# A change to a kernel

A Trainium2 kernel in raw Bass. Each change is traced through the code before it is run; then its result is given, and at the end why.

## The inputs

From the reference program:

~~~python
D_MODEL = 2048
BATCH = 1
SEQ = 256
DEPTH = 1
GRID_W = 64
WIN_H = 8
WIN_W = 16
Q_BLOCK = 128
HEAD_DIM = 128
NA_WIDTH = D_MODEL // 2
NA_HEADS = NA_WIDTH // HEAD_DIM
SSM_WIDTH = D_MODEL // 4
SSM_CH = 16
SSM_GROUPS = SSM_WIDTH // SSM_CH
SSM_STATE = 64
MEM_WIDTH = D_MODEL // 4
MEM_HEADS = 4
MEM_HEAD_DIM = MEM_WIDTH // MEM_HEADS
N_MEM = 256
MIX_WIDTH = NA_WIDTH + SSM_WIDTH + MEM_WIDTH
IN_WIDTH = 3 * NA_WIDTH + SSM_WIDTH + MEM_WIDTH
D_FF = 4 * D_MODEL
EPS = 1e-6
DT_MIN = 1e-3
DT_MAX = 1e-1
LAM_RE_MAX = -1e-4
_first_inputs = first_inputs
_narrow_inputs = first_inputs
HEAD_DIM_2 = 64
GROUP_HEADS = 8
GROUP_WIDTH = GROUP_HEADS * HEAD_DIM_2
N_GROUPS = 4
MIX_WIDTH_2 = N_GROUPS * GROUP_WIDTH
D_FF_2 = 4 * D_MODEL
NEG_INF = -1e30
BIG = 1e9
MLA_Q_RANK = 384
MLA_KV_RANK = 128
MLA_NOPE = 64
MLA_ROPE = 32
MLA_V = HEAD_DIM_2
ROPE_THETA = 10000.0
NSA_KV_HEADS = 2
NSA_KV_WIDTH = NSA_KV_HEADS * HEAD_DIM_2
NSA_CMP_LEN = 32
NSA_CMP_STRIDE = 16
NSA_TOP_N = 8
def setup_inputs(seed=0):
    out = dict(first_inputs(seed))
    for name, value in second_inputs(seed + 1).items():
        if name != "x":
            out[name + "_2"] = value
    return out
def setup_inputs(seed=0):
    import zlib
    import numpy as np
    out = dict(_drawn_inputs(seed))
    spreads = {}
    factors = {'ssm_lam_re': 64.0,
     'b_glu': 3.181,
     'mla_q_norm_2': 8.0,
     'mla_kv_norm_2': 3.906,
     'fox_b_f_2': 23.344,
     'nsa_cmp_pos_2': 3.379,
     'swa_sinks_2': 8.0,
     'ssm_b_re': 3.49,
     'ssm_b_im': 3.377,
     'ssm_c_re': 3.415,
     'ssm_c_im': 3.537}
    for name, (base, spread) in spreads.items():
        noise = np.random.default_rng([zlib.crc32(name.encode()), seed]).standard_normal(out[name].shape)
        drawn = base * np.exp(spread * noise) if base else spread * noise
        out[name] = __import__('jax').numpy.asarray(drawn.astype(out[name].dtype))
    for name, factor in factors.items():
        out[name] = (out[name] * factor).astype(out[name].dtype)
    return out
~~~

## The kernel

This version passes the check below. Parts that the changes do not touch are left out, as marked.

~~~python
import concourse.bass as bass
from concourse import mybir
from contextlib import ExitStack
import numpy as np
S = 256
P = 128
TT = S // P
D = 2048
KT = D // P
DFF = 4 * D
FT = DFF // P
EPS = 1e-6
# ... lines 13 to 31 left out
SPLIT = 2
SLOT = 2048
HALF = SLOT // 2
# ... lines 35 to 39 left out
for _n, _w in GAINS:
    GCOL[_n] = sum(w for n, w in GAINS if n in GCOL)
NG = sum(w for _, w in GAINS)
STREAM = [("memk", 4, True, 1), ("memv", 4, True, 1), ("u", 4, False, 1)]
STREAM += [(g, 4, False, 1) for g in ("q0", "k0", "qm")]
STREAM += [("q1", 4, True, 1), ("k1", 4, True, 1), ("glu", 1, False, 1), ("v0", 4, True, 1), ("v1", 4, True, 1), ("wout1", 16, True, 0), ("ff1_1", 64, True, 16), ("ff2_1", 64, True, 0)]
STREAM += [("mla_c", 4, True, 0), ("small", 2, True, 0), ("nk", 4, True, 0), ("uqa", 1, False, 0), ("uqb", 1, False, 0),
           ("nv", 4, True, 0), ("ukv", 1, False, 0), ("cmpk", 1, False, 0), ("cmpv", 1, False, 0), ("nq", 4, True, 0),
           ("sq", 4, True, 0), ("fq", 4, True, 0), ("fk", 4, True, 0), ("fva", 2, True, 0), ("fvb", 2, True, 0),
           ("wout2", 16, True, 0), ("ff1_2", 64, True, 16), ("ff2_2", 64, True, 0)]
SLOT0 = {n: sum(x[1] for x in STREAM[:i]) for i, (n, *_) in enumerate(STREAM)}
SPLIT0 = {n: sum(x[1] for x in STREAM[:i] if x[2]) for i, (n, *_) in enumerate(STREAM)}
ACC0 = {n: sum(x[3] for x in STREAM[:i]) for i, (n, *_) in enumerate(STREAM)}
SPLIT_OF = {}
for _n, _k, _s, _ in STREAM:
    for _j in range(_k if _s else 0):
        SPLIT_OF[SLOT0[_n] + _j] = SPLIT0[_n] + _j
# ... lines 57 to 95 left out
class Marks:
    def __init__(self, eng, sem, book):
        self.eng, self.sem, self.book, self.n = eng, sem, book, 0
    def did(self, ins, *name):
        ins.then_inc(self.sem, 1)
# ... lines 101 to 103 left out
    def own(self):
        self.eng.wait_ge(self.sem, self.n)
def program(nc, A, out, seen, book):
# ... lines 107 to 111 left out
    with ctx:
        def sem(name):
            return ctx.enter_context(nc.semaphore(name))
        def place(name, a, cols, dt=f32):
            return nc.alloc_sbuf_tensor_at(name, [P, cols], dt, offset=16512 + 4 * a)[:, :]
        def over(name, a, cols):
            return place(name, a, cols, mybir.dt.float32r)
        ring = place("raw_weights", 0, RING * SLOT)
        wh_t, wl_t = over("w_high", 8192, SPLIT * SLOT), over("w_low", 12288, SPLIT * SLOT)
        scratch = place("scratch", 8192, 2 * SPLIT * SLOT)
        xs_t, meml_t = over("x_split", 16384, 2 * KT * S), over("mem_low", 20480, KT * S)
        xn_t, xl_f = place("x_over_high", 16384, KT * S), place("x_over_low", 20480, KT * S)
        xres_t, mix_t = place("residual", 24576, KT * S), place("mixed", 28672, KT * S)
        mixh_t = over("mem_high", 28672, KT * S)
        region = place("region", 32768, 18784)
        ident, ones, gains = place("ident", 51552, P), place("ones", 51680, S), place("gains", 51936, NG)
        rinv, st = place("rinv", 52120, 4 * S), place("small_stats", 53144, 40)
# ... lines 129 to 148 left out
        bbarE, cdE = tiles(place("x_behind", 22528, 2048), 0, 16, P), R(16640, 64, 32)
# ... lines 150 to 153 left out
        angle = [tuple(tiles(scratch, 6144 + 1024 * b + 512 * i, 4, HT) for i in range(2)) for b in range(2)]
        same_step = mix_t[:, 2048 - 256:2048].rearrange("p (i c) -> p i c", c=32)
        rotated = [tuple(R(4096 + 512 * i, 4, HT) for i in range(4)),
# ... lines 157 to 164 left out
        pair_x = [tuple(xs_t[:, 1024 * b + 512 * i:1024 * b + 512 * i + 512] for i in range(2)) for b in range(2)]
# ... lines 166 to 168 left out
        sums_w = {n: (t[:, 1792:3328], t13_low, t[:, 3328:3840]) for n, t in (("ff2_1", mixh_t), ("ff2_2", xres_over))}
        sums_x = {n: (t[:, 0:896], t[:, 896:1792]) for n, t in (("ff2_1", mixh_t), ("ff2_2", xres_over))}
        sums_at = [(rinv, place("sums", 22528, 1024)), (region[:, 16384:17408], region[:, 17408:18432])]
# ... lines 172 to 213 left out
        pe_done, act_done, dve_done, pool_done = sem("pe_done"), sem("act_done"), sem("dve_done"), sem("pool_done")
        slot_loaded = [sem(f"slot{i}_loaded") for i in range(RING)]
        rounded = sem("rounded")
        split_ready = sem("split_ready")
        split_used = sem("split_used")
        acc_freed = sem("acc_freed")
        half_done = sem("half_done")
        hidden_low, hidden_ready = sem("hidden_low"), sem("hidden_ready")
        half0_loaded, quarter_loaded = sem("half0_loaded"), sem("quarter_loaded")
        quarter_rounded, quarter_ready = sem("quarter_rounded"), sem("quarter_ready")
        mem_first = sem("mem_first_tiles_loaded")
        gains_loaded, ident_loaded = sem("gains_loaded"), sem("ident_loaded")
        mem_loaded, x_loaded = [sem(f"mem{c}_loaded") for c in range(4)], sem("x_loaded")
        ssm_loaded, na_loaded = sem("ssm_loaded"), sem("na_loaded")
        blk2_loaded, t5_in, t5_out, t5_loaded = sem("blk2_loaded"), sem("t5_in"), sem("t5_out"), sem("t5_loaded")
        out_written = sem("out_written")
# ... lines 230 to 248 left out
        def wait_piece(eng, product, t, c):
# ... lines 250 to 253 left out
            else:
                eng.wait_ge(split_used, SPLIT0[product] + SLOTS[product])
# ... lines 256 to 263 left out
        def unit(qs, ks, bias, scale, v, mix_tile, base, hd, probs, probTs, nkeys=S, sink=None, gate=None,
                 extra=None, first=True, last=True):
# ... lines 266 to 280 left out
        def duo(heads, q, k, scale, v, outs, biases=None, sink=False, gate=None, extra=False, nkeys=S):
            return dict(heads=heads, q=[q(h) for h in heads], k=[k(h) for h in heads], scale=scale, v=v, outs=outs,
# ... lines 283 to 350 left out
        for g, j in WOVEN_SLOTS:
            TICKS[g, j] = list(range(TAIL0, TAIL0 + WOVEN[g][j]))
            TAIL0 += WOVEN[g][j]
        DONE_BY = {"fq": "sq", "fk": "fq", "fva": "fk", "fvb": "fva"}
        BODY = 8
# ... lines 356 to 362 stand in the diff
        HIDDEN_OF = {"ff2_1": 0, "ff2_2": FT // 4}
        def plain_count(h, r):
# ... lines 365 to 370 stand in the diff
            return hid_f[:, 512 * r + a:512 * r + a + width]
        def scratch_of(h, r):
            return sums_at[1 if (h, r) == (0, SUMMED[0]) else 0]
        def ring_slot(n):
            return ring[:, (n % RING) * SLOT:(n % RING + 1) * SLOT]
        def split_slot(t, k):
            return t[:, (k % SPLIT) * SLOT:(k % SPLIT + 1) * SLOT]
# ... lines 378 to 382 left out
        def _(sp):
            state = {"n": 0}
            def load(src, cols=SLOT):
                n = state["n"]
                if n >= RING:
                    if n - RING in SPLIT_OF:
                        sp.wait_ge(split_ready, 2 * (SPLIT_OF[n - RING] + 1))
                    else:
                        sp.wait_ge(pe_done, at("slot", n - RING))
                dst = ring_slot(n)[:, 0:cols]
# ... lines 393 to 401 left out
            def up(name, w):
                for j in range(BODY):
                    load(rows(w, 512 * (j // 4), 512, SK * (j % 4)))
                n0, k0 = SLOT0[name], SPLIT0[name]
                with sp.Fori(1, FF1_ITERS) as i:
                    for j in range(BODY):
                        sp.wait_ge(split_ready, i * (2 * BODY) + 2 * (k0 + j - RING + 1))
                        kt0 = SK * (j % 4)
                        src = w[kt0 * P:(kt0 + SK) * P, bass.ds(i * 1024 + 512 * (j // 4), 512)]
                        sp.dma_start(ring_slot(n0 + j).rearrange("p (k c) -> p k c", k=SK),
                                     src.rearrange("(k p) c -> p k c", p=P)).then_inc(slot_loaded[(n0 + j) % RING], 16)
                state["n"] = n0 + BODY * FF1_ITERS
            def down(name, w):
                for j in range(BODY):
                    load(rows(w, 0, 1024, 2 * j, 2))
                n0, k0 = SLOT0[name], SPLIT0[name]
                for lo, hi, back, c0 in ((1, FF2_ITERS // 2, 0, 0), (FF2_ITERS // 2, FF2_ITERS, DFF, 1024)):
                    with sp.Fori(lo, hi) as i:
                        for j in range(BODY):
                            sp.wait_ge(split_ready, i * (2 * BODY) + 2 * (k0 + j - RING + 1))
                            src = w[bass.ds(i * (2 * BODY * P) + (2 * P * j - back), 2 * P), c0:c0 + 1024]
                            sp.dma_start(ring_slot(n0 + j).rearrange("p (k c) -> p k c", k=2),
                                         src.rearrange("(k p) c -> p k c", p=P)).then_inc(slot_loaded[(n0 + j) % RING], 16)
                state["n"] = n0 + BODY * FF2_ITERS
            w = A["w_mem_kv"]
            sp.dma_start(ring_slot(0)[:, 0:512], w[0:P, 0:512]).then_inc(quarter_loaded, 16)
            sp.dma_start(mem_f[:, 0:2], A["memT"][:, 0:2]).then_inc(mem_first, 16)
            sp.dma_start(ring_slot(0)[:, 512:1024], w[P:2 * P, 0:512]).then_inc(half0_loaded, 16)
            sp.dma_start(mem_f[:, 2:4], A["memT"][:, 2:4]).then_inc(mem_loaded[0], 16)
            sp.dma_start(ring_slot(0)[:, SLOT // 2:SLOT].rearrange("p (k c) -> p k c", k=2), rows(w, 0, 512, 2, 2)).then_inc(slot_loaded[0], 16)
            state["n"] += 1
            for c in range(1, 4):
                sp.dma_start(mem_f[:, 4 * c:4 * c + 4], A["memT"][:, 4 * c:4 * c + 4]).then_inc(mem_loaded[c], 16)
                load(rows(w, 0, 512, SK * c))
            sp.dma_start(xres[:, :, :], A["xT"]).then_inc(x_loaded, 16)
            load(rows(w, 512, 512, 0))
            sp.dma_start(rinv[:, S:S + 96], A["ssm_p"]).then_inc(ssm_loaded, 16)
            sp.dma_start(bd, A["ssm_b"]).then_inc(ssm_loaded, 16)
            load(rows(w, 512, 512, SK))
            sp.dma_start(cd, A["ssm_c"]).then_inc(ssm_loaded, 16)
            sp.dma_start(iota, A["iota"]).then_inc(ssm_loaded, 16)
            for c in range(2, 4):
                load(rows(w, 512, 512, SK * c))
            w = A["w_in"]
            for c0 in (3072, 0, 1024, 3584, 512, 1536):
                group(w, c0)
            load(rows(A["w_glu"], 0, 512, 0))
            for c0 in (2048, 2560):
                group(w, c0)
            for c0 in (0, D // 2):
                for a in (8, 10):
                    load(rows(A["w_out"], c0, D // 2, a, 2))
            for kt in (*range(12, 16), *range(0, 4)):
                load(A["w_out"][P * kt:P * kt + P, :])
            sp.wait_ge(dve_done, at("scaled", U1 - 1))
            sp.dma_start(xres[:, :, :], A["xT"]).then_inc(x_loaded, 16)
            for kt in range(4, 8):
                load(A["w_out"][P * kt:P * kt + P, :])
            up("ff1_1", A["w_ff1"])
            down("ff2_1", A["w_ff2"])
            w = A["w_in_2"]
# ... lines 463 to 466 left out
            sp.dma_start(region[:, 10240:10784], A["block2"][:, 0:544]).then_inc(blk2_loaded, 16)
            sp.dma_start(region[:, 10784:10880], A["block2"][:, 1056:1152]).then_inc(blk2_loaded, 16)
            sp.dma_start(mix_t[:, 1024:1536], A["block2"][:, 544:1056]).then_inc(blk2_loaded, 16)
            sp.dma_start(mix_t[:, 3328:3584], A["cmp_w2"]).then_inc(blk2_loaded, 16)
            sp.dma_start(mix_t[:, 3584:3648], A["cmp_pos"]).then_inc(blk2_loaded, 16)
            group(w, 2560)
            for j in range(2):
                load(rows(A["w_uq"], 384 * j, 384, 0, 3), 3 * 384)
            group(w, 3072, 384)
            load(A["w_ukv"], 1024)
            for j in range(2):
                load(A["cmp_w1"][j])
# ... lines 479 to 483 left out
            for c0 in (0, D // 2):
                for a in (0, 2):
                    load(rows(A["w_out_2"], c0, D // 2, a, 2))
            for kt in (*range(8, 16), *range(4, 8)):
                load(A["w_out_2"][P * kt:P * kt + P, :])
            up("ff1_2", A["w_up_2"])
            down("ff2_2", A["w_down_2"])
# ... lines 491 to 493 left out
                else:
                    sp.wait_ge(dve_done, at("final", "out", t, c))
                r = slice(P * t, P * t + P)
                sp.dma_start(out[:, 4 * c:4 * c + 4, r], xn[:, 4 * c:4 * c + 4, r]).then_inc(out_written, 16)
            sp.wait_ge(out_written, len(OUT_ORDER) * 16)
# ... lines 499 to 504 stand in the diff
        TURN_AFTER = 0
        BU_AFTER = {2 + PERIOD * i: i for i in range(CHUNKS)}
        Y_AFTER = {**{11 + PERIOD * i: i for i in range(CHUNKS - 2)}, 49: CHUNKS - 2, 58: CHUNKS - 1}
        UNITS_AFTER = {70 + 4 * i: i for i in range(11)}
        GLU_AFTER, SSM_SUM_AFTER, MEM_SUM_AFTER = 79, 98, 103
        @block.tensor
        def _(pe):
            m = Marks(pe, pe_done, book)
            state = {"n": 0}
            def take():
# ... lines 515 to 517 left out
                return n, ring_slot(n)
# ... lines 519 to 562 left out
            def group3(name, norm_name, h, l, form="wide", width=512, sk=SK, after=None):
                acc_free(name)
                cols = width // P
                for j in range(KT // sk):
                    k = SPLIT_OF[SLOT0[name] + j]
                    wh, wl = (split_slot(t, k)[:, 0:sk * width].rearrange("p (k c) -> p k c", k=sk) for t in (wh_t, wl_t))
                    for q in range(sk):
# ... lines 570 to 574 left out
                        elif name == "memk" and kt == 1:
                            pe.wait_ge(split_ready, 1)
                        elif q % (sk // 2) == 0:
                            pe.wait_ge(split_ready, 2 * k + 1 + q // (sk // 2))
# ... lines 579 to 584 left out
            def split_group(name, form="wide", between=None):
                acc_free(name)
                for j in range(KT // SK):
                    k = SPLIT_OF[SLOT0[name] + j]
                    state["n"] += 1
                    if name == "q1":
                        pe.wait_ge(dve_done, at("x", "low", j))
                    wh, wl = (split_slot(t, k).rearrange("p (k c) -> p k c", k=SK) for t in (wh_t, wl_t))
                    for q in range(SK):
                        kt = SK * j + q
                        if q % (SK // 2) == 0:
                            pe.wait_ge(split_ready, 2 * k + 1 + q // (SK // 2))
# ... lines 597 to 613 left out
            def up(name, norm_name, product, scaled_by=None, between=None):
                k0, a0 = SPLIT0[name], ACC0[name]
# ... lines 616 to 619 left out
                def low(g, w, kt):
# ... lines 621 to 624 left out
                def body(i, first=False):
                    if first:
                        first_columns(product, scaled_by)
                    for j in range(BODY):
# ... lines 629 to 631 left out
                        pe.wait_ge(split_ready, i * (2 * BODY) + 2 * k + (1 if first and j < 4 else 2))
                        wh, wl = (split_slot(t, k).rearrange("p (k c) -> p k c", k=SK) for t in (wh_t, wl_t))
                        for q in range(SK):
                            kt = SK * (j % 4) + q
                            if first and j < 4 and q == SK // 2:
                                pe.wait_ge(split_ready, 2 * k + 2)
# ... lines 638 to 651 left out
                            if first and j < 4:
                                last = low(g, wl[:, q], kt)
                        if not (first and j < 4):
                            for q in range(SK):
                                last = low(g, wl[:, q], SK * (j % 4) + q)
# ... lines 657 to 664 left out
            def down(name):
                k0, a0 = SPLIT0[name], ACC0[name]
                th, t13_low, t2_low = sums_w[name]
                sh, sl = sums_x[name]
                def plain(h, r, banks=(0, 1, 2, 3)):
                    n, k = plain_count(h, r), k0 + PAIRS * h + r
                    x_high, x_low = pair_x[n % 2]
                    wh, wl = split_slot(wh_t, k0 + n), split_slot(wl_t, k0 + n)
# ... lines 673 to 678 stand in the diff
                        t, o = b // 2, ps[:, 4 + b, :]
                        if (h, r) == (1, 0):
                            pe.wait_ge(dve_done, at(name, "kept", b))
                        for q in range(2):
                            x, c = slice(256 * q + P * t, 256 * q + P * t + P), slice(1024 * q + 512 * (b % 2), 1024 * q + 512 * (b % 2) + 512)
# ... lines 684 to 686 left out
                        if r == PAIRS - 1 and b < 3:
# ... lines 688 to 690 left out
                def summed(h, r):
                    k, s = k0 + PAIRS * h + r, SUMMED0[name] + summed_count(h, r)
                    def product(bank, x, wh, wl, c, d=None):
                        x, o, d = slice(P * x, P * x + P), ps[:, bank, :], c if d is None else d
                        c, d = slice(512 * c, 512 * c + 512), slice(512 * d, 512 * d + 512)
                        begin = r == SUMMED[0] and bank < 4
# ... lines 697 to 699 left out
                    if (h, r) == (0, SUMMED[0]):
                        pe.wait_ge(acc_freed, a0)
                    elif r == SUMMED[0]:
                        pe.wait_ge(dve_done, at(name, "combined", 1))
                    pe.wait_ge(sums_ready, 3 * s + 2)
                    pe.wait_ge(split_ready, 2 * k + 1)
# ... lines 706 to 710 left out
                    pe.wait_ge(split_ready, 2 * k + 2)
# ... lines 712 to 714 left out
                for h in range(2):
                    crossed = PAIRS - 2 if (name, h) == ("ff2_2", 1) else PAIRS
                    for r in range(crossed):
                        if r in SUMMED:
# ... lines 719 to 721 left out
                    for banks in ((0, 1, 2), (3,)):
                        for r in range(crossed, PAIRS):
                            plain(h, r, banks)
                state["n"] += 2 * PAIRS
            def token_sum(name, sq):
# ... lines 727 to 729 left out
                m.did(last, name, "sum")
# ... lines 731 to 881 left out
            def left_half(k, n, pos, first):
                pe.wait_ge(split_ready, 2 * k + n + 1)
# ... lines 884 to 888 left out
            def first_rows(k, order, free, between):
                for i, t in enumerate(order):
                    pe.wait_ge(*free[t])
                    for n in range(2):
                        if i == 0:
                            pe.wait_ge(split_ready, 2 * k + n + 1)
# ... lines 895 to 901 left out
            def right_halves(k, pos, first, before=()):
                pe.wait_ge(split_ready, 2 * k + 2)
# ... lines 904 to 913 left out
            def full_rows(name, norm_name):
                for j in range(4, 2 * BODY):
                    k = SPLIT0[name] + j
                    pe.wait_ge(dve_done, at(norm_name, "out", j // 4))
                    pe.wait_ge(split_ready, 2 * k + 2)
# ... lines 919 to 1057 left out
            def dense(name, form="wide", width=512, sk=SK, after=None):
# ... lines 1059 to 1063 left out
                for j in range(KT // sk):
                    k = SPLIT_OF[SLOT0[name] + j]
                    wh, wl = (split_slot(t, k)[:, 0:sk * width].rearrange("p (k c) -> p k c", k=sk) for t in (wh_t, wl_t))
                    for q in range(sk):
                        kt = sk * j + q
                        if q % (sk // 2) == 0:
                            pe.wait_ge(split_ready, 2 * k + 1 + q // (sk // 2))
# ... lines 1071 to 1221 left out
        def _(act):
# ... lines 1223 to 1275 left out
            def half_rows(name, product, scale=None):
# ... lines 1277 to 1279 left out
                act.wait_ge(split_used, SPLIT0[product] + SLOTS[product])
                m.did(nc.scalar.activation(ytok[:, 1, RIGHT], half_rows_ps(product, 1, True), ACT.Copy,
                                           scale=1.0 if scale is None else scale[:, 1:2]), name, "rows_a")
            def round_slot(name, j, i=0, cols=SLOT):
                n, k = SLOT0[name] + j, SPLIT0[name] + j
                act.wait_ge(slot_loaded[n % RING], i * (16 * BODY // RING) + 16 * (n // RING + 1))
                if k >= SPLIT:
                    act.wait_ge(split_used, i * BODY + (k - SPLIT + 1))
                for h in range(2):
                    r = slice(cols // 2 * h, cols // 2 * (h + 1))
                    nc.scalar.activation(split_slot(wh_t, k)[:, r], ring_slot(n)[:, r], ACT.Copy).then_inc(rounded, 1)
            def round_part(name, j, h):
                n, k = SLOT0[name] + j, SPLIT0[name] + j
                act.wait_ge(slot_loaded[n % RING], 16 * (n // RING + 1))
                if k >= SPLIT:
                    act.wait_ge(split_used, k - SPLIT + 1)
                r = slice(SLOT // 2 * h, SLOT // 2 * (h + 1))
                nc.scalar.activation(split_slot(wh_t, k)[:, r], ring_slot(n)[:, r], ACT.Copy).then_inc(rounded, 1)
# ... lines 1298 to 1314 left out
            def evac_hidden(name, g, i=0):
                act.wait_ge(split_used, i * BODY + (SPLIT0[name] + 4 * (g + 1)))
# ... lines 1317 to 1332 left out
            def final_left(t):
                act.wait_ge(chunk_ready, PLAIN0["ff2_2"] + plain_count(1, 29))
# ... lines 1335 to 1340 left out
            def final_root(t):
                v = var[:, t:t + 1]
                act.wait_ge(dve_done, at("final", "rec", t))
                m.did(nc.scalar.activation(v, v, ACT.Sqrt, scale=float(D)), "final", "root", t)
                m.own()
                for c in (1, 3):
                    y = ytok[:, t, 512 * c:512 * c + 512]
                    m.did(nc.scalar.activation(y, y, ACT.Copy, scale=v), "final", "row", t, c)
            def final_out(t, c):
                act.wait_ge(pe_done, at("final", "turned", t, c))
                for k in range(4):
                    m.did(nc.scalar.activation(xn[:, 4 * c + k, P * t:P * t + P], turned_bank(t, c)[:, k], ACT.Copy,
                                               scale=gain("final", 4 * c + k)), "final", "out", t, c)
# ... lines 1354 to 1368 left out
            def plain(name, h, r):
                n, k, c = SLOT0[name] + PAIRS * h + r, SPLIT0[name] + plain_count(h, r), plain_count(h, r)
                if h == 0:
                    act.wait_ge(hidden_ready, HIDDEN_OF[name] + r // 2 + 1)
                act.wait_ge(split_used, SPLIT0[name] + (slot_before(c - 2, PLAIN) + 1 if c >= 2 else c - 1))
                act.wait_ge(gains_loaded, 16)
                nc.scalar.activation(pair_x[c % 2][0], pair_of(r), ACT.Copy).then_inc(chunk_rounded, 1)
                act.wait_ge(slot_loaded[n % RING], 16 * (n // RING + 1))
# ... lines 1377 to 1382 stand in the diff
                sums_a, sums_b = scratch_of(h, r)
                th, sh = sums_w[name][0], sums_x[name][0]
                if h == 0:
                    act.wait_ge(hidden_ready, HIDDEN_OF[name] + r // 2 + 1)
                if c:
                    act.wait_ge(quad_used, s)
                else:
                    act.wait_ge(split_used, SPLIT0[name])
# ... lines 1391 to 1394 left out
                for half_ in range(2):
                    a = slice(SLOT // 2 * half_, SLOT // 2 * (half_ + 1))
                    nc.scalar.activation(quad_high[:, a], w[:, a], ACT.Copy).then_inc(rounded, 1)
                if c:
                    act.wait_ge(split_used, SPLIT0[name] + slot_before(c - 1, SUMMED) + 1)
# ... lines 1400 to 1402 left out
            def first_product(name, passes):
                act.wait_ge(split_used, SPLIT0[name] + PAIRS * (passes - 1) + SUMMED[-1] + 1)
                act.wait_ge(t5_out, 16)
                if (name, passes) == ("ff2_2", 2):
# ... lines 1407 to 1409 left out
            def down(name, pending, between=None, home_done=None):
                for h in range(2):
                    for r in range(PAIRS):
                        if r in SUMMED:
# ... lines 1414 to 1418 left out
                        if (h, r) == (1, PAIRS // 2) and between is not None:
                            between()
                        if (h, r) in ((1, PAIRS - 4), (1, PAIRS - 3)) and home_done is not None:
                            home_done(r - (PAIRS - 4))
                        if r == PAIRS - 3:
                            first_product(name, h + 1)
            def home_row(name, t):
                act.wait_ge(dve_done, at("ff2_1", "kept", 3))
                act.wait_ge(chunk_ready, PLAIN0["ff2_1"] + plain_count(1, 25))
# ... lines 1428 to 1457 left out
            def round_half(name, j, h):
                n, k = SLOT0[name] + j, SPLIT0[name] + j
                if h == 0:
                    act.wait_ge(slot_loaded[n % RING], 16 * (n // RING + 1))
                    act.wait_ge(split_used, k - SPLIT + 1)
                r = slice(HALF * h, HALF * (h + 1))
                nc.scalar.activation(split_slot(wh_t, k)[:, r], ring_slot(n)[:, r], ACT.Copy).then_inc(rounded, 1)
# ... lines 1465 to 1500 left out
            act.dma_start(gains[:, :], A["gains"]).then_inc(gains_loaded, 16)
            act.dma_start(ident[:, :], A["ident"]).then_inc(ident_loaded, 16)
# ... lines 1503 to 1509 left out
            for c in range(4):
                for half in range(2):
                    if (c, half) == (0, 0):
                        act.wait_ge(quarter_loaded, 16)
                        nc.scalar.activation(wh_t[:, 0:512], ring[:, 0:512], ACT.Copy).then_inc(quarter_rounded, 1)
                        mem_high(c, half)
                        act.wait_ge(half0_loaded, 16)
                        nc.scalar.activation(wh_t[:, 512:1024], ring[:, 512:1024], ACT.Copy).then_inc(rounded, 1)
# ... lines 1518 to 1575 left out
            def na_loads():
                act.wait_ge(dve_done, at("x", "out"))
                act.wait_ge(dve_done, at("cd_stepped"))
                act.dma_start(na_mask, A["na_mask"]).then_inc(na_loaded, 16)
# ... lines 1580 to 1671 left out
            act.wait_ge(split_used, SPLIT0["v1"] + 2)
# ... lines 1673 to 1695 left out
            act.dma_start(hot, A["t5"][:, 0:512]).then_inc(t5_in, 16)
            act.dma_start(rel[0:BUCKETS], A["rel"]).then_inc(t5_in, 16)
            act.dma_start(t5mask, A["t5"][:, 512:1024]).then_inc(t5_in, 16)
# ... lines 1699 to 1788 left out
            for (g, j), (nxt, q) in zip(WOVEN_SLOTS, AHEAD):
                ticks = TICKS[g, j]
                for c, p in enumerate(ticks):
# ... lines 1792 to 1810 left out
                    if p == FOX0 + 2:
                        m.own()
                        m.did(nc.scalar.activation(xo[:, 8:12], mix[:, 12:16], ACT.Square), "window", "sq", 1)
                        act.wait_ge(split_used, SPLIT0["fvb"] + 1)
# ... lines 1815 to 1837 left out
            down("ff2_2", lambda: evac_hidden("ff1_2", 1, FF1_ITERS - 1))
# ... lines 1839 to 1849 left out
        def _(pool):
# ... lines 1851 to 1855 left out
            for i in range(CHUNKS):
# ... lines 1857 to 1859 left out
                m.did(nc.gpsimd.tensor_scalar(whole, whole, MAGIC, MAGIC, ALU.add, ALU.subtract))
# ... lines 1861 to 1864 left out
                m.did(nc.gpsimd.tensor_tensor(turns, turns, whole, ALU.subtract))
# ... lines 1866 to 1869 left out
            pool.wait_ge(na_loaded, 16 * 17)
            for h in range(NA_HEADS):
                m.did(nc.gpsimd.tensor_tensor(na_bias[:, h], na_bias[:, h], na_mask, ALU.add), "na_masked")
            def gather(name, c, sq, a):
                pool.wait_ge(act_done, at(name, "sq", c))
# ... lines 1875 to 1883 stand in the diff
            m.did(nc.gpsimd.tensor_tensor(mla_sq[:, 0], mla_sq[:, 0], mla_sq[:, 2], ALU.add), "mlan", "gathered", 0)
# ... lines 1885 to 1890 stand in the diff
            V = nc.vector
            def tt(o, a, b, op, *name):
                m.did(V.tensor_tensor(o, a, b, op), *name)
            def fold(name, sq, cs=(1, 2, 3)):
                for c in cs:
# ... lines 1896 to 1904 left out
            def token_factor(name):
                dve.wait_ge(pe_done, at(name, "sum"))
# ... lines 1907 to 1941 left out
            def rows(name, product, scale=None):
                if scale is None:
# ... lines 1944 to 1946 left out
                dve.wait_ge(split_used, SPLIT0[product] + SLOTS[product])
                if scale is None:
                    ins = V.tensor_copy(ytok[:, 1, LEFT], half_rows_ps(product, 1, False))
                else:
                    ins = V.tensor_scalar(ytok[:, 1, LEFT], rows_ps(1)[:, LEFT], scale[:, 1:2], None, ALU.mult)
                m.did(ins, name, "rows")
            def wait_bank(name, passes, b):
                if b < 3:
                    dve.wait_ge(bank_done, BANK0[name] + 3 * (passes - 1) + b + 1)
                else:
                    dve.wait_ge(split_used, SPLIT0[name] + PAIRS * passes)
            def combine(name, passes):
# ... lines 1959 to 1964 left out
                tt(h22, ps[:, 1, :], h21, ALU.subtract)
                tt(h12, ps[:, 1, :], h12, ALU.subtract, name, "combined", passes)
# ... lines 1967 to 1971 left out
            def whole(name, t, c):
                b = 2 * t + c - 2
                wait_bank("ff2_1", 2, b)
# ... lines 1975 to 1987 left out
            def final_left(t):
                dve.wait_ge(chunk_rounded, PLAIN0["ff2_2"] + plain_count(1, 29))
                dve.wait_ge(chunk_ready, PLAIN0["ff2_2"] + plain_count(1, 29))
# ... lines 1991 to 1999 left out
            def final_whole(t, c):
                b = 2 * t + c - 2
                wait_bank("ff2_2", 2, b)
# ... lines 2003 to 2035 left out
            def moments(name, dims, bank=4):
                dve.wait_ge(pe_done, at(name, "sum"))
# ... lines 2038 to 2045 left out
            def moment(name, row, d, got):
                dve.wait_ge(pe_done, at(name, "sum"))
# ... lines 2048 to 2059 left out
            def part_low(name, product, c):
# ... lines 2061 to 2063 left out
                tt(xl[:, r], mix[:, a:a + 4], xh[:, r].bitcast(f32), ALU.subtract, name, "out", c)
            def low_gained(name, t, after):
                dve.wait_ge(act_done, at(name, "high", t))
                m.did(V.scalar_tensor_tensor(xl[:, t], xres[:, t], gain(name, t), xh[:, t].bitcast(f32),
                                             ALU.mult, ALU.subtract), name, "out", t)
# ... lines 2069 to 2072 left out
            def slot_half(name, j, h, i=0, cols=SLOT):
                n, k = SLOT0[name] + j, SPLIT0[name] + j
                dve.wait_ge(rounded, i * (2 * BODY) + (2 * k + h + 1))
                r = slice(cols // 2 * h, cols // 2 * (h + 1))
                V.tensor_tensor(split_slot(wl_t, k)[:, r], ring_slot(n)[:, r], split_slot(wh_t, k)[:, r].bitcast(f32),
                                ALU.subtract).then_inc(split_ready, 1)
            def low(name, j, i=0, cols=SLOT):
                for h in range(2):
                    slot_half(name, j, h, i, cols)
            def norm_split(name, src, full, h, l, groups, col=None):
                dve.wait_ge(act_done, at(name, "rinv"))
                m.own()
                def lows(c):
                    dve.wait_ge(act_done, at(name, "high", c))
                    r = slice(4 * c, 4 * c + 4)
                    tt(l[:, r], full[:, r], h[:, r].bitcast(f32), ALU.subtract, name, "out", c)
# ... lines 2089 to 2100 left out
            def up(name, norm_name, between=None):
# ... lines 2102 to 2111 left out
                def body(i, first=False):
                    for j in range(4 if first else 0, BODY):
                        low(name, j, i)
# ... lines 2115 to 2133 left out
            def down(name, up_ends, home_done=None, ahead=None):
                sh, sl = sums_x[name]
                th, t13_low, t2_low = sums_w[name]
                def plain(h, r):
                    n, k, c = SLOT0[name] + PAIRS * h + r, SPLIT0[name] + plain_count(h, r), plain_count(h, r)
# ... lines 2139 to 2149 stand in the diff
                    t1, t2, t13 = sums_a[:, 0:512], sums_b[:, 0:512], sums_a.rearrange("p (b c) -> p b c", c=512)
                    s1, s2, s4 = sums_b[:, 512:640], sums_b[:, 768:896], sums_b[:, 896:1024]
                    s13 = sums_b[:, 512:768].rearrange("p (b c) -> p b c", c=P)
                    x = pair_of(r).rearrange("p (b c) -> p b c", c=P)
                    if h == 0:
                        dve.wait_ge(hidden_ready, HIDDEN_OF[name] + r // 2 + 1)
                    if (h, r) == (0, SUMMED[0]):
                        dve.wait_ge(t5_out, 16)
                    elif (h, r) == (0, SUMMED[1]):
                        dve.wait_ge(split_used, SPLIT0[name])
                    c = summed_count(h, r)
                    if c:
                        dve.wait_ge(split_ready, 2 * (SPLIT0[name] + slot_before(c - 1, SUMMED) + 1))
                    V.tensor_tensor(s13, x[:, 0:2], x[:, 2::-2], ALU.subtract).then_inc(sums_made, 1)
# ... lines 2164 to 2166 left out
                    V.tensor_tensor(s2, s1, x[:, 1], ALU.subtract).then_inc(sums_made, 1)
# ... lines 2168 to 2173 left out
                def summed(h, r):
                    n, k, s = SLOT0[name] + PAIRS * h + r, SPLIT0[name] + PAIRS * h + r, SUMMED0[name] + summed_count(h, r)
                    sums_a, sums_b = scratch_of(h, r)
                    dve.wait_ge(sums_rounded, 4 * s + 1)
                    V.tensor_tensor(sl[:, 0:384], pair_of(r, P, 384), sh[:, 0:384].bitcast(f32), ALU.subtract).then_inc(sums_ready, 1)
                    dve.wait_ge(rounded, 2 * k + 2)
                    V.tensor_tensor(quad_low, ring_slot(n), quad_high.bitcast(f32), ALU.subtract).then_inc(split_ready, 1)
                    dve.wait_ge(sums_rounded, 4 * s + 2)
                    V.tensor_tensor(sl[:, 384:896], sums_b[:, 512:1024], sh[:, 384:896].bitcast(f32), ALU.subtract).then_inc(sums_ready, 1)
                    dve.wait_ge(sums_rounded, 4 * s + 3)
                    V.tensor_tensor(t13_low, sums_a, th[:, 0:1024].bitcast(f32), ALU.subtract).then_inc(sums_ready, 1)
                    dve.wait_ge(sums_rounded, 4 * s + 4)
                    V.tensor_tensor(t2_low, sums_b[:, 0:512], th[:, 1024:1536].bitcast(f32), ALU.subtract).then_inc(split_ready, 1)
                last_summed, last_squared = up_ends
                for h in range(2):
                    for r in range(PAIRS):
                        if (h, r) in ((1, PAIRS - 3), (1, PAIRS - 2)) and home_done is not None:
                            home_done(r - (PAIRS - 3))
                        if r == PAIRS - 2:
                            combine(name, h + 1)
                        if (h, r) == (1, PAIRS - 1) and ahead is not None:
                            for t in range(TT):
                                ahead(t)
                        if r == 0:
                            sums(h, SUMMED[0])
                            if h:
                                keep(name, 0)
                        elif r + 1 in SUMMED[1:]:
                            sums(h, r + 1)
                        if r in SUMMED:
# ... lines 2204 to 2234 left out
                    ins = V.tensor_scalar(e, scores_ps(i, S), x["scale"], None, ALU.mult)
                else:
                    ins = V.scalar_tensor_tensor(e, scores_ps(i, S), x["scale"], x["bias"], ALU.mult, ALU.add)
# ... lines 2238 to 2254 left out
            def low_half(name, j, h):
                n, k = SLOT0[name] + j, SPLIT0[name] + j
                dve.wait_ge(rounded, 2 * k + h + 1)
                r = slice(HALF * h, HALF * (h + 1))
                V.tensor_tensor(split_slot(wl_t, k)[:, r], ring_slot(n)[:, r], split_slot(wh_t, k)[:, r].bitcast(f32),
                                ALU.subtract).then_inc(split_ready, 1)
# ... lines 2261 to 2274 left out
                        ins = V.scalar_tensor_tensor(by_t(prob2[:, r, a, 0:TT * n]), by_t(ps[:, 4 + a, 0:TT * n]), x["scale"],
                                                     near(h, slice(CMP_LEN - 1, S, CMP_STRIDE)), ALU.mult, ALU.add)
# ... lines 2277 to 2336 left out
            for c in range(4):
                for half in range(2):
                    if (c, half) == (0, 0):
                        dve.wait_ge(quarter_rounded, 1)
                        V.tensor_tensor(wl_t[:, 0:512], ring[:, 0:512], wh_t[:, 0:512].bitcast(f32), ALU.subtract).then_inc(quarter_ready, 1)
                        mem_low(c, half)
                        dve.wait_ge(rounded, 1)
                        V.tensor_tensor(wl_t[:, 512:1024], ring[:, 512:1024], wh_t[:, 512:1024].bitcast(f32), ALU.subtract).then_inc(split_ready, 1)
# ... lines 2345 to 2352 left out
            dve.wait_ge(pe_done, at("mem", "sum"))
# ... lines 2354 to 2362 left out
            dve.wait_ge(split_used, SPLIT0["memk"] + 4)
# ... lines 2364 to 2443 left out
            dve.wait_ge(split_used, SPLIT0["memv"] + 4)
# ... lines 2445 to 2592 left out
            dve.wait_ge(pe_done, at("attn2", "sum"))
# ... lines 2594 to 2681 left out
            for (g, j), (nxt, q) in zip(WOVEN_SLOTS, AHEAD):
                ticks = TICKS[g, j]
                for c, p in enumerate(ticks):
# ... lines 2685 to 2689 left out
                    if (g, j) == ("fk", 3):
                        dve.wait_ge(split_used, SPLIT0["fk"] + 4)
# ... lines 2692 to 2784 left out
def kernel(**inputs):
    import concourse.bacc as bacc
    from concourse.bass_utils import run_bass_kernel_spmd
    data = pack(inputs)
    def build(seen, book):
        nc = bacc.Bacc("TRN2", target_bir_lowering=False, num_devices=1)
        A = {k: nc.dram_tensor(f"in_{k}", v.shape, mybir.dt.from_np(v.dtype), kind="ExternalInput").ap() for k, v in data.items()}
# ... lines 2792 to 2800 left out
~~~

## The check

Each version is built for the chip and then run in the instruction-level simulator with its race detector on. The run must end, and the outputs must be finite and agree with the reference within bounds. A version can fail by a data race, a semaphore race, a deadlock, NaN or inf, wrong values, a read of memory that it has not written, or a refusal by the build. The simulator fills memory that was never written with NaN and refuses most reads of bytes that still belong to an earlier tile.

## Change 1, to the kernel above

~~~diff
--- before.py
+++ after.py
@@ -356,7 +356,8 @@
         FF1_ITERS = DFF // 1024
         WOUT_ITERS, FF2_ITERS = KT // BODY, FT // BODY
         PAIRS = FT // 2
-        SUMMED = (2, 5, 7, 10, 12, 15, 17, 20, 22, 25, 27)
+        SUMMED = tuple(range(2, 28, 2))
+        ADDED = tuple(range(3, 28, 2))
         PLAIN = tuple(r for r in range(PAIRS) if r not in SUMMED)
         SUMMED0, PLAIN0 = {"ff2_1": 0, "ff2_2": 2 * len(SUMMED)}, {"ff2_1": 0, "ff2_2": 2 * len(PLAIN)}
         BANK0 = {"ff2_1": 0, "ff2_2": 6}
@@ -365,6 +366,8 @@
             return len(PLAIN) * h + sum(q < r for q in PLAIN)
         def summed_count(h, r):
             return len(SUMMED) * h + sum(q < r for q in SUMMED)
+        def added_count(name, h, r):
+            return len(ADDED) * (2 * (name == "ff2_2") + h) + sum(q < r for q in ADDED)
         def slot_before(count, slots):
             return PAIRS * (count // len(slots)) + slots[count % len(slots)]
         def pair_of(r, a=0, width=512):
@@ -499,6 +502,7 @@
         chunk_rounded, chunk_ready = sem("chunk_rounded"), sem("chunk_ready")
         sums_made, sums_rounded, sums_ready = sem("sums_made"), sem("sums_rounded"), sem("sums_ready")
         bank_done, quad_used = sem("bank_done"), sem("quad_used")
+        negated, low_added = sem("negated"), [sem(f"low{i}_added") for i in range(2)]
         HIDDEN0 = {"ff1_1": 0, "ff1_2": FT // 4}
         GAINS_OF = {"mlp": "mlp_pre"}
         PERIOD = 6
@@ -673,6 +677,9 @@
                     if banks[0] == 0:
                         pe.wait_ge(chunk_ready, PLAIN0[name] + n + 1)
                         pe.wait_ge(split_ready, 2 * (k + 1))
+                        if r in ADDED:
+                            a = added_count(name, h, r)
+                            pe.wait_ge(low_added[a % 2], 16 * (a // 2 + 1))
                     if (h, r) == (0, 0):
                         pe.wait_ge(acc_freed, a0 - 1)
                     for b in banks:
@@ -1377,6 +1384,8 @@
                 for half_ in range(2):
                     w = slice(SLOT // 2 * half_, SLOT // 2 * (half_ + 1))
                     nc.scalar.activation(split_slot(wh_t, k)[:, w], ring_slot(n)[:, w], ACT.Copy).then_inc(rounded, 1)
+                    if half_ == 0 and r in ADDED:
+                        nc.scalar.activation(split_slot(wl_t, k)[:, w], ring_slot(n)[:, w], ACT.Copy, scale=-1.0).then_inc(negated, 1)
             def summed(name, h, r):
                 n, c = SLOT0[name] + PAIRS * h + r, summed_count(h, r)
                 s, w = SUMMED0[name] + c, ring_slot(n)
@@ -1875,9 +1884,17 @@
                 m.did(nc.gpsimd.tensor_tensor(sq[:, a:a + 2], sq[:, a:a + 2], sq[:, a + 2:a + 4], ALU.add))
                 m.own()
                 m.did(nc.gpsimd.tensor_tensor(sq[:, a], sq[:, a], sq[:, a + 1], ALU.add), name, "gathered", c)
+            def lows_added(name, w):
+                for h in range(2):
+                    for r in ADDED:
+                        k, a = SPLIT0[name] + plain_count(h, r), added_count(name, h, r)
+                        pool.wait_ge(negated, a + 1)
+                        pool.dma_start(split_slot(wl_t, k)[:, 0:HALF], w[2 * P * r:2 * P * r + P, 1024 * h:1024 * h + 1024].bitcast(mybir.dt.float32r),
+                                       accum_op=ALU.add).then_inc(low_added[a % 2], 16)
             gather("ssmn", 0, early_sq, 0)
             gather("memn", 0, early_sq, 4)
             gather("outn", 0, near_sq, 0)
+            lows_added("ff2_1", A["w_ff2"])
             pool.wait_ge(act_done, at("mlan", "sq", 0))
             m.did(nc.gpsimd.tensor_tensor(mla_sq[:, 0], mla_sq[:, 0], mla_sq[:, 1], ALU.add))
             m.own()
@@ -1885,6 +1902,7 @@
             gather("latent", 0, xo, 0)
             gather("window", 0, xo, 4)
             gather("window", 1, xo, 8)
+            lows_added("ff2_2", A["w_down_2"])
         @block.vector
         def _(dve):
             m = Marks(dve, dve_done, book)
@@ -2139,11 +2157,11 @@
                     x_high, x_low = pair_x[c % 2]
                     dve.wait_ge(chunk_rounded, PLAIN0[name] + c + 1)
                     V.tensor_tensor(x_low, pair_of(r), x_high.bitcast(f32), ALU.subtract).then_inc(chunk_ready, 1)
-                    for half_ in range(2):
+                    for half_ in range(1 if r in ADDED else 0, 2):
                         w = slice(SLOT // 2 * half_, SLOT // 2 * (half_ + 1))
                         dve.wait_ge(rounded, 2 * (SPLIT0[name] + PAIRS * h + r) + half_ + 1)
                         V.tensor_tensor(split_slot(wl_t, k)[:, w], ring_slot(n)[:, w], split_slot(wh_t, k)[:, w].bitcast(f32),
-                                        ALU.subtract).then_inc(split_ready, 1)
+                                        ALU.subtract).then_inc(split_ready, 2 if r in ADDED else 1)
                 def sums(h, r):
                     n, s = SLOT0[name] + PAIRS * h + r, SUMMED0[name] + summed_count(h, r)
                     (sums_a, sums_b), w = scratch_of(h, r), ring_slot(n).rearrange("p (b c) -> p b c", c=512)
~~~

### Trace

1. The hunks, in order.
- `SUMMED` becomes 2, 4, ..., 26 (13 entries, was 11); new `ADDED` = 3, 5, ..., 27 (13 entries). `PLAIN`, `SUMMED0` and `PLAIN0` follow.
- New `added_count`.
- New semaphores `negated`, `low_added[0..1]`.
- PE `plain`: waits on `low_added[a % 2]` for r in `ADDED`.
- ACT `plain`: an extra Copy with `scale=-1.0` from `ring_slot(n)` into the first half of `split_slot(wl_t, k)`, incrementing `negated`.
- Pool: `lows_added`, an accumulating DMA from DRAM `w` into `split_slot(wl_t, k)[:, 0:HALF]`, called for both down products.
- DVE `plain`: for r in `ADDED` half 0 is skipped, and half 1 increments `split_ready` by 2.

2. Counts. FT = 64, PAIRS = 32. PLAIN = 0, 1, 3, 5, ..., 27, 28, 29, 30, 31, which is 2 + 13 + 4 = 19, and 19 + 13 = 32. `SUMMED0["ff2_2"]` = 26, `PLAIN0["ff2_2"]` = 38. The constants `plain_count(1, 29)` and `plain_count(1, 25)` name plain rows: 29 and 25 are both in PLAIN. They evaluate to 19 + 16 = 35 and 19 + 14 = 33, the chunk count just before those rows. `SUMMED[0]` stays 2; `SUMMED[1]` moves from 5 to 4 and `SUMMED[-1]` from 27 to 26, and both are used by name. The bodies behind those waits are left out.

3. Do the new semaphores count correctly? `added_count` gives a = 0 for (ff2_1, 0, 3), 12 for (0, 27), 13 for (1, 3), 26 for (ff2_2, 0, 3) and 51 for (ff2_2, 1, 27). ACT increments `negated` in that same order, and Pool waits `negated >= a + 1`. PE waits 16 on `low_added[0]` for a = 0, 16 on `low_added[1]` for a = 1, and 416 on `low_added[1]` for a = 51. Could two DMAs be in flight on one semaphore, the hazard the Trainium skill's "DMA: Bandwidth & Descriptors" warns of? DMA a+2 follows the negation at r+4, which sits behind `act.wait_ge(split_used, ... slot_before(c - 2, PLAIN) + 1 ...)`. For r = 7, c = 4, `slot_before(2)` = 3, so PE has finished r = 3, which it did only after its `low_added[0] >= 16` wait. Across the halves, a = 13 (1, 3) has c = 21 and waits for slot (1, 0), well after a = 11. One DMA per semaphore at a time.

4. `split_ready` totals. Each slot still adds 2. For an ADDED slot k the value jumps from 2k to 2k + 2. The PE wait `2 * (k + 1)` and the SP wait `2 * (k0 + j - RING + 1)` are even. The odd wait `2 * k + 1` belongs to `summed` slots, whose increments stay single. No printed wait falls inside a jump.

5. Is the slot `wl_t` free when ACT writes it? The ACT write follows the `split_used` wait of step 3, for the plain row two back, which used the same `k % SPLIT` slot. The DMA follows `negated`. DVE writes only columns 1024:2048 of that slot, disjoint from 0:1024. PE reads after `low_added` and `split_ready`. Those accesses are ordered.

6. Does the ring slot stay valid for the new ACT read? SP reloads ring slot n % RING after `sp.wait_ge(split_ready, ... 2 * (k0 + j - RING + 1))`. DVE posts that +2 after `dve.wait_ge(rounded, 2 * (...) + half_ + 1)` with half_ = 1, the increment of the second-half Copy. On ACT the order is half-0 Copy (`rounded`), negation (`negated`), half-1 Copy (`rounded`). The Trainium skill's "PSUM — Partial Sum Buffer" gives ScalarE a strict FIFO queue and has an engine-attached increment fire at completion. The negation lies ahead of the half-1 Copy in that queue, so its ring read is covered only through that same-engine order. No wait names `negated` on the path to SP; this is the thinnest ordering in the change, and it holds by the FIFO statement.

7. Pool's queue. `lows_added("ff2_1")` sits after `gather("outn", 0, ...)`, which precedes the first MLP, and before the `mlan` wait, which belongs to the second block. It waits on ACT's `negated`, and PE waits on its DMAs. Nothing printed in `down` waits on a later Pool instruction. `lows_added("ff2_2")` is last. No cycle is formed by these lines.

8. Is the source the same data as half 0? SP's `down` loads rows `i*2048 + 256*j - back`, so pair r is rows 256r to 256r + 256, columns `c0:c0 + 1024`, with k = 0 in ring columns 0:1024. Pool reads `w[2*P*r : 2*P*r + P, 1024*h : 1024*h + 1024]`: for r = 3, h = 0, rows 768:896; for r = 27, h = 1, rows 6912:7040, columns 1024:2048. Shape [128, 1024] on both sides, inside [8192, 2048].

9. Legality of the DMA. The skill's DMA page ties accumulate and cast to GpSimd, and says a float32r source is read as float32, so a float32r destination always casts. The DMA is issued by `pool`, the allowed queue, with an SBUF destination. On whether cast and accumulate combine, and on what the cast does to the summed bits, the Trainium skill does not say. A refusal at build is therefore an open possibility that the printed lines neither show nor exclude.

10. Values. The removed DVE op wrote `ring - wh.bitcast(f32)`, the residual w − high, where high is what an ACT Copy leaves in the float32r tile `wh_t`. The new ACT Copy reads `ring_slot(n)` rather than `wh`, but its output `wl_t` is also declared by `over`, as float32r, so it undergoes the same output conversion. With sign-symmetric rounding it holds −high. The DMA adds w: w − high, a small exactly representable difference. Question: if the DMA rounds the source before adding, the low becomes 0? Then 13 of 64 k-tiles per pass lose their low term, an error of the size of float32r rounding on a fifth of the contraction. Whether this occurs and whether it exceeds the bounds is not settled by the code. If ACT did not round at all, both old and new lows would be 0. Every byte the DMA accumulates onto is written by the negation first, so no unwritten memory is read.

11. Space. Three more semaphores, against the 256 on the core, of which some are reserved; no new SBUF or PSUM tensors.

12. Weighing. No fault is certain on the printed lines: counts, indices and waits agree in steps 2 to 8. Possible faults, in the order they would be met: a build refusal of the float32r accumulating DMA (step 9); a reported race between the negation's ring read and SP's reload (step 6); wrong values from the cast (step 10); a schedule constant in omitted lines tied to the old `SUMMED`. The riskiest new access is the accumulating DMA into `wl_t`, closed before by `pool.wait_ge(negated, a + 1)` and after by `pe.wait_ge(low_added[a % 2], 16 * (a // 2 + 1))`. The forecast is a pass, held with moderate confidence.

Verdict before the run: it passes the check (chance of passing: 57 in 100).

### Result

The version passed the check. It also gave the right result on a Trainium2 chip.

## Why change 1 passed

A near version read memory that it had not written, or went out of bounds:

~~~text
RuntimeError: Attempt to read data for sbuf tensor w_low_51 (id: 8) accessed memory that's potentially conflicting with
  - w_low_sums_53 (line 116, 
~~~

From that version to this one:

~~~diff
--- before.py
+++ after.py
@@ -120,5 +120,4 @@
         wh_t, wl_t = over("w_high", 8192, SPLIT * SLOT), over("w_low", 12288, SPLIT * SLOT)
         scratch = place("scratch", 8192, 2 * SPLIT * SLOT)
-        wl_f = place("w_low_sums", 12288, SPLIT * SLOT)
         xs_t, meml_t = over("x_split", 16384, 2 * KT * S), over("mem_low", 20480, KT * S)
         xn_t, xl_f = place("x_over_high", 16384, KT * S), place("x_over_low", 20480, KT * S)
@@ -1387,6 +1386,5 @@
                     nc.scalar.activation(split_slot(wh_t, k)[:, w], ring_slot(n)[:, w], ACT.Copy).then_inc(rounded, 1)
                     if half_ == 0 and r in ADDED:
-                        act.wait_ge(rounded, 2 * (SPLIT0[name] + PAIRS * h + r) + 1)
-                        nc.scalar.activation(split_slot(wl_f, k)[:, w], split_slot(wh_t, k)[:, w].bitcast(f32), ACT.Copy, scale=-1.0).then_inc(negated, 1)
+                        nc.scalar.activation(split_slot(wl_t, k)[:, w], ring_slot(n)[:, w], ACT.Copy, scale=-1.0).then_inc(negated, 1)
             def summed(name, h, r):
                 n, c = SLOT0[name] + PAIRS * h + r, summed_count(h, r)
@@ -1892,5 +1890,5 @@
                         k, a = SPLIT0[name] + plain_count(h, r), added_count(name, h, r)
                         pool.wait_ge(negated, a + 1)
-                        pool.dma_start(split_slot(wl_f, k)[:, 0:HALF], w[2 * P * r:2 * P * r + P, 1024 * h:1024 * h + 1024],
+                        pool.dma_start(split_slot(wl_t, k)[:, 0:HALF], w[2 * P * r:2 * P * r + P, 1024 * h:1024 * h + 1024].bitcast(mybir.dt.float32r),
                                        accum_op=ALU.add).then_inc(low_added[a % 2], 16)
             gather("ssmn", 0, early_sq, 0)
~~~

The most fragile place is half 0 of the low slot for rows in `ADDED`. It is now written by the ACT negation and the accumulating DMA, then read by PE as `split_slot(wl_t, k0 + n)`. It holds because both writers name `wl_t`, the tensor PE reads, with `pool.wait_ge(negated, a + 1)` before the DMA and `pe.wait_ge(low_added[a % 2], 16 * (a // 2 + 1))` after it.

The near version wrote those bytes through `wl_f = place("w_low_sums", 12288, SPLIT * SLOT)`, a float32 tensor over the same offset as `w_low`. Its run stopped on a read of `w_low_51` "potentially conflicting with" `w_low_sums_53`. The message names no instruction; the reader is likely PE's matmul in `plain`. The deciding rule comes from the check and the message: most reads are refused while the bytes still belong to another tensor. The semaphores ordered those accesses, so this is the simulator's bookkeeping; the near version on a chip is not run.

Writing into the float32r `wl_t` let the negation take `ring_slot(n)` directly, which likely rounds as the Copy into `wh_t` does. The DMA source is bitcast to float32r to match. The Trainium skill's "DMA: Bandwidth & Descriptors" says such a destination casts and needs GpSimd, the queue used. `scratch` also covers those bytes in the passing kernel; its uses are largely left out.

The trace in hindsight. Steps 5 and 10 decided it: writers and reader ordered, and the negation writes `wl_t` before the DMA accumulates. Step 10 did not name the same-tensor rule as the safeguard.

Step 2 is false in "19 + 14 = 33": the plain rows below 25 are 0, 1 and the eleven odd rows 3 to 23, so `plain_count(1, 25)` is 19 + 13 = 32; the verdict does not rest on that number. Step 3 stands: `plain_count(0, 7)` counts 0, 1, 3, 5, giving 4, and a = 51 gives 16 × 26 = 416.

The build accepted cast with accumulate (step 9), no race was reported on the ring read (step 6), and values held, on the chip too (step 10). Step 2 rested on left-out bodies; step 10's −high was a guess about rounding.

To carry over. When a change moves the writer of an SBUF region to another engine or DMA, check that the new writes use the same tensor the later reader uses, since the simulator refuses most reads of bytes that were last written through a second tensor placed at the same offset.
